# A change to a kernel

A Trainium2 kernel in Tile. Each change is traced through the code before it is run; then its result is given, and at the end why.

## The inputs

From the reference program:

~~~python
D_MODEL = 1024
BATCH = 1
SEQ = 512
DEPTH = 2
GRID_W = 64
CTX_LEN = 256
HEAD_DIM = 64
ROT_PER_AXIS = HEAD_DIM // 2
ROPE_THETA = 10000.0
GDN_HEADS = 8
GDN_DK = 64
GDN_DV = 64
GDN_CONV = 5
GDN_CHUNK = 64
GA_HEADS = 4
GA_KV = 2
WA_HEADS = 4
WA_KV = 2
WINDOW = 128
Q_BLOCK = 128
D_FF = 4 * D_MODEL
N_MOD = 6
RMS_EPS = 1e-6
A_QKV = GDN_HEADS * (2 * GDN_DK + GDN_DV)
A_Z = GDN_HEADS * GDN_DV
A_GATES = 2 * GDN_HEADS
B_QKV = (GA_HEADS + 2 * GA_KV) * HEAD_DIM
C_QKV = (WA_HEADS + 2 * WA_KV) * HEAD_DIM
D_IN = A_QKV + A_Z + 2 * A_GATES + B_QKV + C_QKV
D_MIX = GDN_HEADS * GDN_DV + GA_HEADS * HEAD_DIM + WA_HEADS * HEAD_DIM
kernel_name = "hybrid_gdn_gqa_swa_flow_block"
_drawn_inputs = setup_inputs
def setup_inputs(seed: int = 0) -> dict:
    key = jax.random.key(seed)
    ks = jax.random.split(key, 24)
    f32 = jnp.float32
    L = DEPTH
    def nrm(k, shape, scale):
        return jax.random.normal(k, shape, f32) * scale
    def gain(k, shape):
        return 1.0 + 0.02 * jax.random.normal(k, shape, f32)
    dt = jnp.exp(jax.random.uniform(ks[10], (L, 2, GDN_HEADS), f32, math.log(1e-3), math.log(1e-1)))
    return {
        "x": nrm(ks[0], (BATCH, SEQ, D_MODEL), 1.0),
        "c": nrm(ks[1], (BATCH, D_MODEL), 1.0),
        "ctx": nrm(ks[2], (BATCH, CTX_LEN, D_MODEL), 1.0),
        "c_ctx": nrm(ks[3], (D_MODEL,), 1.0),
        "w_mod": nrm(ks[4], (L, D_MODEL, N_MOD * D_MODEL), 0.5 * D_MODEL ** -0.5),
        "b_mod": nrm(ks[5], (L, N_MOD * D_MODEL), 0.01),
        "g_attn": gain(ks[6], (L, D_MODEL)),
        "w_in": nrm(ks[7], (L, D_MODEL, D_IN), D_MODEL ** -0.5),
        "gdn_conv_w": nrm(ks[8], (L, GDN_CONV, A_QKV), GDN_CONV ** -0.5),
        "gdn_a_log": jnp.log(jax.random.uniform(ks[9], (L, 2, GDN_HEADS), f32, 1.0, 16.0)),
        "gdn_dt_bias": dt + jnp.log(-jnp.expm1(-dt)),
        "gdn_norm_g": gain(ks[11], (L, GDN_DV)),
        "ga_q_norm_g": gain(ks[12], (L, HEAD_DIM)),
        "ga_k_norm_g": gain(ks[13], (L, HEAD_DIM)),
        "wa_q_norm_g": gain(ks[14], (L, HEAD_DIM)),
        "wa_k_norm_g": gain(ks[15], (L, HEAD_DIM)),
        "wa_sink": nrm(ks[16], (L, WA_HEADS), 1.0),
        "w_out": nrm(ks[17], (L, D_MIX, D_MODEL), D_MIX ** -0.5),
        "g_mlp": gain(ks[18], (L, D_MODEL)),
        "w_mlp_in": nrm(ks[19], (L, D_MODEL, D_FF), D_MODEL ** -0.5),
        "w_mlp_out": nrm(ks[20], (L, D_FF, D_MODEL), D_FF ** -0.5),
    }
def setup_inputs(seed=0):
    import zlib
    import numpy as np
    out = dict(_drawn_inputs(seed))
    spreads = {}
    factors = {'g_attn': 8.0,
     'gdn_norm_g': 8.0,
     'ga_q_norm_g': 8.0,
     'ga_k_norm_g': 8.0,
     'wa_q_norm_g': 8.0,
     'wa_k_norm_g': 8.0,
     'wa_sink': 8.0,
     'g_mlp': 4.515}
    for name, (base, spread) in spreads.items():
        noise = np.random.default_rng([zlib.crc32(name.encode()), seed]).standard_normal(out[name].shape)
        drawn = base * np.exp(spread * noise) if base else spread * noise
        out[name] = __import__('jax').numpy.asarray(drawn.astype(out[name].dtype))
    for name, factor in factors.items():
        out[name] = (out[name] * factor).astype(out[name].dtype)
    return out
~~~

## The kernel

This version passes the check below. Parts that the changes do not touch are left out, as marked.

~~~python
import math
from contextlib import ExitStack
import numpy as np
import concourse.bacc as bacc
import concourse.bass as bass
import concourse.tile as tile
from concourse import mybir
F32 = mybir.dt.float32
F32R = mybir.dt.float32r
I32 = mybir.dt.int32
AF = mybir.ActivationFunctionType
ALU = mybir.AluOpType
AX = mybir.AxisListType
P = 128
D = 1024
KT = 8
NL = 512
NC = 256
DEPTH = 2
UNITS = [(4, 5), (5, 4), (0, 3), (1, 2), (2, 1), (3, 0)]
H = 8
EPS = 1e-6
BASE = 16
GROUPS = [(1, 3, 5, 7), (9, 11), (13, 15)]
NEG = -1.0e30
SLOTS_G = 47
SLOTS_B = 13
RATIO = 1.5
ROUND = 300
BURST = 0
KEEP = 0.1
DIAG = 2
DPX = True
DPU = False
DPW = False
STAGGER = 3
WORKERS = 3
SCANPOS = 0
LATER = 0
KEEPP = 1
BANKS = {"pj": 4, "pa": 4}
_CONST = {}
def _constants():
    i = np.arange(128)
    m = i % 64
    same = (i // 64)[:, None] == (i // 64)[None, :]
    t, j = m[:, None], m[None, :]
    f = np.arange(64)[None, :]
    parts = [
        ("ident", np.eye(128)),
        ("ones", np.ones((128, 128))),
        ("same", same),
        ("bdb", (i // BASE)[:, None] == (i // BASE)[None, :]),
        ("inc", np.concatenate([t <= f, t >= f], 1)),
        ("blk", (t // BASE) == (f // BASE)),
        ("off", np.where((t // BASE) == (f // BASE), (t == f) - 1.0, 0.0)),
        ("dlt", (t % BASE) == np.arange(BASE)[None, :]),
        ("asel", np.concatenate([np.broadcast_to(((i % 24 // 6 == h) & (i < 48))[:, None], (128, 128)) for h in range(4)], 1)),
        ("aqt", (i % 6)[:, None] == np.arange(6)[None, :]),
        ("hsel", (i // 64)[:, None] == np.arange(2)[None, :]),
        ("eps", np.full((128, 1), EPS)),
        ("bandl", np.where(np.arange(128)[None, :] >= i[:, None], 0.0, NEG)),
        ("bandr", np.where(np.arange(128)[None, :] <= i[:, None], 0.0, NEG)),
    ]
    s = BASE
# ... lines 66 to 71 left out
    inv = np.float32(10000.0) ** (-np.arange(half, dtype=np.float32) / np.float32(half))
    tok = np.arange(NL)
    ar = (tok // 64).astype(np.float32)[:, None] * inv
    ac = (tok % 64).astype(np.float32)[:, None] * inv
# ... lines 76 to 80 left out
    at = 0
# ... lines 82 to 85 left out
_CONSTS = _constants()
NCONST = _CONST["Mle"][0]
_PAR = {}
# ... lines 89 to 93 left out
NPAR = _at
TM = [("Bq", 2080), ("Bkv", 2336), ("Cq", 2592), ("Ckv", 2848), ("z0", 1536), ("z1", 1792)]
def lay_out(inp):
    g = {k: np.asarray(v) for k, v in inp.items()}
    x = np.concatenate([g["x"][0], g["ctx"][0]], 0)
    out = {"xT": np.ascontiguousarray(x.T.reshape(KT, P, NL + NC).transpose(1, 0, 2))}
    c = np.stack([g["c"][0], g["c_ctx"]], 1)
    out["cT"] = np.ascontiguousarray(c.reshape(KT, P, 2).transpose(1, 0, 2))
    wm = g["w_mod"].reshape(DEPTH, KT, P, 3, 2, 1024)
    out["w_mod"] = np.ascontiguousarray(wm.transpose(0, 3, 1, 4, 2, 5))
    par = np.zeros((DEPTH, P, NPAR), np.float32)
    def put(name, a):
        o, w = _PAR[name]
        par[:, :, o:o + w] = a
    def fm(a, n):
        return a.reshape(DEPTH, n, P).transpose(0, 2, 1)
    def row(a):
        return np.broadcast_to(a.reshape(DEPTH, 1, -1), (DEPTH, P, a.size // DEPTH))
    put("g_attn", fm(g["g_attn"], 8))
    put("g_mlp", fm(g["g_mlp"], 8))
    put("b_mod", fm(g["b_mod"], 48))
    put("conv", g["gdn_conv_w"].reshape(DEPTH, 5, 12, P).transpose(0, 3, 2, 1).reshape(DEPTH, P, 60))
    put("a_log", row(g["gdn_a_log"]))
    put("dt", row(g["gdn_dt_bias"]))
    put("norm", row(g["gdn_norm_g"]))
    for n, q, k in (("gB", "ga_q_norm_g", "ga_k_norm_g"), ("gC", "wa_q_norm_g", "wa_k_norm_g")):
        put(n, row(np.concatenate([g[q]] * 4 + [g[k]] * 2, 1)))
    put("sink", row(g["wa_sink"]))
    out["par"] = par
    wi = g["w_in"].reshape(DEPTH, KT, P, -1)
    out["w_qkv"] = np.ascontiguousarray(
        wi[..., :1536].reshape(DEPTH, KT, P, 12, P).transpose(0, 3, 2, 1, 4)).reshape(DEPTH, 12, P, 1024)
    tm = [wi[..., o:o + 256].reshape(DEPTH, 2, 4, P, 256).transpose(0, 1, 3, 2, 4) for _, o in TM]
    out["w_tm"] = np.ascontiguousarray(np.stack(tm, 1)).reshape(DEPTH, 6, 2, P, 1024)
    out["w_gate"] = np.ascontiguousarray(wi[..., 2048:2080].transpose(0, 2, 1, 3)).reshape(DEPTH, P, 256)
    def slices(w, nk, nj):
        return np.ascontiguousarray(
            w.reshape(DEPTH, nk, KT, P, nj, P).transpose(0, 1, 4, 3, 2, 5)).reshape(DEPTH, nk, nj, P, 1024)
    out["w_out"] = slices(g["w_out"], 1, 8)
    out["w1"] = slices(g["w_mlp_in"], 1, 32)
    out["w2"] = slices(g["w_mlp_out"], 4, 8)
    out["consts"] = _CONSTS
    return out
class Model:
    def __init__(self, ctx, tc, nc, a, out, dbg=None, stop=None):
        self.tc, self.nc, self.a, self.out, self.dbg, self.stop = tc, nc, a, out, dbg or {}, stop
        self.n = 0
        pool = lambda name, bufs, **k: ctx.enter_context(tc.tile_pool(name=name, bufs=bufs, **k))
        self.cp = pool("cp", 1)
        self.gp = pool("gp", SLOTS_G)
        self.bp = pool("bp", SLOTS_B)
        self.sp = pool("sp", 3)
        self.wp = pool("wp", 3)
        self.pp = pool("pp", 4, space=bass.MemoryType.PSUM)
        self.dp = pool("dp", 1, space=bass.MemoryType.DRAM)
        self.filler = self.filler2 = None
        self.debt = self.keep = 0.0
        self.wlist, self.wready, self.wlive = [], [], 0
    def nm(self, s):
        self.n += 1
        return f"{s}_{self.n}"
    def g(self, s, dt=F32, shape=(P, 512)):
        return self.gp.tile(list(shape), dt, tag="g", name=self.nm(s))
    def b(self, s, dt=F32, shape=(P, 1024)):
        return self.bp.tile(list(shape), dt, tag="b", name=self.nm(s))
    def pair(self, s, n, src, pool=None):
        t = self.b(s, F32R, (P, 2, NL)) if n == NL else self.g(s, F32R, (P, 2, NC))
        self.split(t[:, 0, :], t[:, 1, :], src)
        return t[:, 0, :], t[:, 1, :]
    def w4(self, s, dt=F32R, shape=(P, 1024)):
        return self.wp.tile(list(shape), dt, tag="w4", bufs=6, name=self.nm(s))
    def dram(self, s, shape, dt=F32):
        return self.dp.tile(list(shape), dt, tag=f"{s}{self.l}", name=f"{s}{self.l}")
    def ps(self, s, shape=(P, 512), tag="pa"):
        return self.pp.tile(list(shape), F32, tag=tag, bufs=BANKS[tag], name=self.nm(s))
    def sm(self, s, cols, tag, bufs=None, dt=F32):
        return self.sp.tile([P, cols], dt, tag=tag, name=self.nm(s), **({"bufs": bufs} if bufs else {}))
    def C(self, name):
        o, w = _CONST[name]
        return self.cst[:, o:o + w]
    def par(self, name):
        o, w = _PAR[name]
        return self.pt[:, o:o + w]
    def dump_fm(self, name, y):
        if name in self.dbg and self.l == 0:
            for k in range(KT):
                for (o, n), (hi, lo) in zip(((0, NL), (NL, NC)), y[k]):
                    t = self.g("dbg")
                    self.tt(t[:, :n], hi.bitcast(F32), lo.bitcast(F32), ALU.add)
                    self.nc.sync.dma_start(self.dbg[name][:, k, o:o + n], t[:, :n])
    def dump(self, name, ap):
        if name in self.dbg and self.l == 0:
            self.nc.sync.dma_start(self.dbg[name], ap)
    def tt(self, out, a, b, op, eng=None):
        (eng or self.nc.vector).tensor_tensor(out, a, b, op=op)
    def mul(self, out, a, b, eng=None):
        self.tt(out, a, b, ALU.mult, eng)
    def act(self, out, x, f, **k):
        self.nc.scalar.activation(out, x, f, **k)
    def split(self, hi, lo, x):
        self.act(hi, x, AF.Copy)
        self.tt(lo, x, hi.bitcast(F32), ALU.subtract)
    def rsqrt(self, x, cols, scale, eps, mult=1.0, tag=""):
        nc = self.nc
        b = 3 if cols == 4 else 1
        v = self.sm("rv", cols, f"rv{cols}", b)
        y = self.sm("ry", cols, f"ry{cols}{tag}", b)
        t = self.sm("rt", cols, f"rt{cols}", b)
        nc.vector.tensor_scalar(v, x, scale, eps, op0=ALU.mult, op1=ALU.add)
        yi = y.bitcast(I32)
        nc.vector.tensor_scalar(yi, v.bitcast(I32), 1, None, op0=ALU.logical_shift_right)
        nc.vector.tensor_scalar(yi, yi, -1, 0x5F3759DF, op0=ALU.mult, op1=ALU.add)
        for it in range(3):
            last = it == 2
            self.mul(t, y, y)
            self.mul(t, t, v)
            c = mult if last else 1.0
            nc.vector.tensor_scalar(t, t, -0.5 * c, 1.5 * c, op0=ALU.mult, op1=ALU.add)
            self.mul(y, y, t)
        return y
    def mm3(self, ps, lh, ll, rh, rl, start, stop):
        mm = self.nc.tensor.matmul
        mm(ps, lh, rh, start=start, stop=False)
        mm(ps, lh, rl, start=False, stop=False)
        mm(ps, ll, rh, start=False, stop=stop)
    def stage(self, ap):
        st = self.wp.tile([P, 1024], F32, tag="wst", name=self.nm("wst"))
        self.nc.sync.dma_start(st, ap)
        return st
    def weight(self, ap):
        st = self.stage(ap)
        hi, lo = self.w4("whi"), self.w4("wlo")
        self.split(hi, lo, st)
        return hi, lo
    def ahead(self):
        while self.wlist and self.wlive < 3:
            self.wready.append(self.weight(self.wlist.pop(0)))
            self.wlive += 1
    def take(self):
        self.ahead()
        return self.wready.pop(0)
    def release(self):
        self.wlive -= 1
        self.ahead()
    def mod_steps(self, l):
        nc = self.nc
        mod = self.cp.tile([P, 2, 48], F32, tag=f"mod{l}", name=f"mod{l}")
        pm = self.cp.tile([P, NPAR], F32, tag="par", name=f"par{l}")
        nc.sync.dma_start(pm, self.a["par"][l])
        aa = self.cp.tile([P, 2, 2, 8], F32, tag=f"amul{l}", name=f"amul{l}")
        self.mods[l] = (mod, aa, pm)
        o, _ = _PAR["b_mod"]
        for r in range(3):
            ps = self.ps("modps", tag="pj")
            for k in range(KT):
                for hf in range(2):
                    st = self.stage(self.a["w_mod"][l, r, k, hf])
                    for q in range(2):
                        j = hf * 2 + q
                        nc.tensor.matmul(ps[32 * j:32 * j + 32, :], self.cs[:, k, :], st[:, q * 512:q * 512 + 512],
                                         start=k == 0, stop=k == KT - 1)
                    yield
            sb = self.g("modsb")
            self.act(sb, ps, AF.Copy)
            tp = self.ps("modtp", tag="pj")
            for b in range(4):
                nc.tensor.transpose(tp[:, b * P:(b + 1) * P], sb[:, b * P:(b + 1) * P], self.C("ident"))
            v = tp.rearrange("p (b j s) -> p b j s", b=4, j=4)
            bm = pm[:, o + r * 16:o + r * 16 + 16].rearrange("p (j b) -> p b j", j=4)
            for cond in range(2):
                ov = mod[:, cond, r * 16:r * 16 + 16].rearrange("p (j b) -> p b j", j=4)
                self.tt(ov, v[:, :, :, cond], bm, ALU.add)
            for w, (sc, gn) in enumerate(((8, "g_attn"), (32, "g_mlp"))):
                if sc // 16 == r:
                    go, _ = _PAR[gn]
                    for cond in range(2):
                        nc.vector.scalar_tensor_tensor(aa[:, w, cond, :], mod[:, cond, sc:sc + 8], 1.0,
                                                       pm[:, go:go + 8], op0=ALU.add, op1=ALU.mult)
            yield
    def pump(self, n=1):
        for _ in range(n):
            if self.filler is not None:
                try:
                    next(self.filler)
                except StopIteration:
                    self.filler = None
    def drain(self):
        while self.filler is not None:
            self.pump()
    def norm_begin(self, with_ctx):
        self.nacc = None
        self.nctx = with_ctx
    def norm_add(self, k):
        first = self.nacc is None
        if first:
            self.nacc = (self.g("nal"), self.g("nac") if self.nctx else None)
        for acc, x, n in ((self.nacc[0], self.xl[k], NL), (self.nacc[1], self.xc[k], NC)):
            if acc is None:
                continue
            if first:
                self.act(acc[:, :n], x, AF.Square)
            else:
                t = self.g("nsq")
                self.act(t[:, :n], x, AF.Square)
                self.tt(acc[:, :n], acc[:, :n], t[:, :n], ALU.add)
    def norm_end(self, l, w):
        nc = self.nc
        mod, aa, _ = self.mods[l]
        r = []
        for acc, n in zip(self.nacc, (NL, NC)):
            if acc is None:
                r.append(None)
                continue
            ps = self.ps("nps")
            nc.tensor.matmul(ps[:, :n], self.C("ones"), acc[:, :n], start=True, stop=True)
            rt = self.g("nr")
            self.act(rt[:, :n], ps[:, :n], AF.Ln, scale=1.0 / D, bias=self.C("eps"))
            self.act(rt[:, :n], rt[:, :n], AF.Exp, scale=-0.5)
            r.append(rt)
        y = []
        for k in range(KT):
            row = []
            for cond, (x, n, rt) in enumerate(((self.xl[k], NL, r[0]), (self.xc[k], NC, r[1]))):
                if rt is None:
                    continue
                t = self.g("ny")
                self.mul(t[:, :n], x, rt[:, :n])
                nc.vector.tensor_scalar(t[:, :n], t[:, :n], aa[:, w, cond, k:k + 1],
                                        mod[:, cond, 24 * w + k:24 * w + k + 1], op0=ALU.mult, op1=ALU.add)
                row += [self.pair("y", n, t[:, :n])]
            if len(row) == 1:
                row.append(None)
            y.append(row)
        return y
    def fm_steps(self, w, src, with_ctx=True, order=range(KT)):
        out = []
        hi, lo = w
        for i, n in ((0, NL), (1, NC))[:2 if with_ctx else 1]:
            ps = self.ps("pf", tag="pj")
            for q, k in enumerate(order):
                self.mm3(ps[:, :n], hi[:, k * P:k * P + P], lo[:, k * P:k * P + P], *src[k][i], q == 0, q == KT - 1)
                yield 1.25 * n
            out.append(ps)
        return out if with_ctx else (out[0], None)
    def all_of(self, steps):
        try:
            while True:
                next(steps)
        except StopIteration as e:
            return e.value
    def fm_slice(self, *a):
        return self.all_of(self.fm_steps(*a))
    def layer(self, l):
        nc = self.nc
        last = l == DEPTH - 1
        self.l, self.last = l, last
        _, _, self.pt = self.mods[l]
        y = self.norm_end(l, 0)
        self.dump_fm("y", y)
        self.wlist = [self.a["w_qkv"][l, s] for s in self.kvq_order(0)]
        tm = lambda i: [self.a["w_tm"][l, i, q] for q in range(2)]
        self.wlist += tm(4) + tm(0) + tm(1)
        self.wlist += [self.a["w_qkv"][l, s] for s in self.kvq_order(1)]
        self.wlist += tm(2) + tm(3) + tm(5)
        self.ahead()
        self.gates(y)
        self.kvq_begin()
        self.all_of(self.gdn_kvq(y, 0))
        self.mixf = {}
        self.filler2 = self.side(y)
        del y
        for _ in self.gdn_steps():
            self.feed(ROUND)
        if self.filler2 is not None:
            self.all_of(self.filler2)
        self.filler2 = None
        mix = []
        for k in range(KT):
            f = self.mixf[k]
            mix.append([self.pair("mx", NL, f[0]), None if last else self.pair("mx", NC, f[1])])
        self.mixf = None
        self.dump_fm("mix", mix)
        self.norm_begin(not last)
        mod, _, _ = self.mods[l]
        self.load_x(not last)
        for j in range(KT):
            w = self.weight(self.a["w_out"][l, 0, j])
            pl, pc = self.fm_slice(w, mix, not last, (4, 5, 6, 7, 0, 1, 2, 3))
            self.residual(j, pl, pc, mod, 16)
            self.norm_add(j)
        del mix
        y = self.norm_end(l, 1)
        if l == 0 and "xa" in self.dbg:
            for k in range(KT):
                nc.sync.dma_start(self.dbg["xa"][:, k, :NL], self.xl[k])
                nc.sync.dma_start(self.dbg["xa"][:, k, NL:], self.xc[k])
        if not last:
            self.filler = self.mod_steps(l + 1)
        self.mlp(y)
        if l == 0 and "x1" in self.dbg:
            for k in range(KT):
                nc.sync.dma_start(self.dbg["x1"][:, k, :NL], self.xl[k])
                nc.sync.dma_start(self.dbg["x1"][:, k, NL:], self.xc[k])
    def side(self, y):
        yield from self.tm_z(y, 0)
        HB = yield from self.tm_heads(y, 0, "B")
        yield from self.gdn_kvq(y, 1)
        HC = yield from self.tm_heads(y, 2, "C")
        yield from self.tm_z(y, 1)
        del y
        yield from self.attention(HB, False, 4)
        yield from self.attention(HC, True, 6)
        while self.filler is not None:
            self.pump()
            yield 1700
    def feed(self, ns):
        self.debt -= ns * RATIO
        self.keep -= ns * KEEP
        if self.debt < -BURST:
            self.keep = min(self.keep, self.debt)
        while self.keep < 0 and self.filler2 is not None:
            try:
                p = self.tc.cur_priority
                self.tc.cur_priority = p + LATER
                c = next(self.filler2)
                self.tc.cur_priority = p + (self.tc.cur_priority - p - LATER if KEEPP else 0)
                self.keep += c
                self.debt += c
            except StopIteration:
                self.filler2 = None
        self.keep = max(self.keep, 0) if self.keep > 0 else self.keep
        if self.filler2 is None:
            self.debt = self.keep = 0.0
    def load_x(self, ctx):
        nc = self.nc
        self.xl, self.xc = [], []
        for k in range(KT):
            x = self.g("xl")
            nc.scalar.dma_start(x, self.xsrc[:, k, 0:NL])
            self.xl.append(x)
            if ctx:
                if k % 2 == 0:
                    x2 = self.g("xc", F32, (P, 2, NC))
                    nc.scalar.dma_start(x2, self.xsrc[:, k:k + 2, NL:])
                self.xc.append(x2[:, k % 2, :])
            else:
                self.xc.append(None)
    def residual(self, j, pl, pc, mod, off):
        nc = self.nc
        nc.vector.scalar_tensor_tensor(self.xl[j], pl, mod[:, 0, off + j:off + j + 1], self.xl[j],
                                       op0=ALU.mult, op1=ALU.add)
        if pc is not None:
            nc.vector.scalar_tensor_tensor(self.xc[j], pc[:, :NC], mod[:, 1, off + j:off + j + 1], self.xc[j],
                                           op0=ALU.mult, op1=ALU.add)
    def mlp(self, y):
        nc = self.nc
        l, last = self.l, self.last
        mod, _, _ = self.mods[l]
        if not last:
            self.xsrc2 = self.dp.tile([P, KT, NL], F32, tag=f"xs{l}", name=f"xs{l}")
        for q in range(4):
            hid = []
            for s in range(KT):
                w = self.weight(self.a["w1"][l, 0, q * KT + s])
                pl, pc = self.fm_slice(w, y, not last)
                row = []
                for ps, n in ((pl, NL), (pc, NC)):
                    if ps is None:
                        row.append(None)
                        continue
                    r = self.g("hr")
                    self.act(r[:, :n], ps[:, :n], AF.Relu)
                    if n == NL:
                        hi, lo = self.g("hh", F32R), self.g("hl", F32R)
                    else:
                        both = self.g("hc", F32R, (P, 2, NC))
                        hi, lo = both[:, 0, :], both[:, 1, :]
                    self.act(hi, r[:, :n], AF.Square)
                    self.mul(r[:, :n], r[:, :n], r[:, :n])
                    self.tt(lo, r[:, :n], hi.bitcast(F32), ALU.subtract)
                    row.append((hi, lo))
                hid.append(row)
                self.pump()
            if q == 3:
                self.drain()
                self.norm_begin(True)
            for j in range(KT):
                w = self.weight(self.a["w2"][l, q, j])
                pl, pc = self.fm_slice(w, hid, not last)
                self.residual(j, pl, pc, mod, 40)
                if q == 3:
                    if last:
                        nc.sync.dma_start(self.out[:, j, :], self.xl[j])
                    else:
                        nc.scalar.dma_start(self.xsrc2[:, j, :], self.xl[j])
                        self.norm_add(j)
                self.pump()
    def gates(self, y):
        nc = self.nc
        st = self.g("gst", F32, (P, 256))
        nc.sync.dma_start(st, self.a["w_gate"][self.l])
        wg = self.g("gw", F32R, (P, KT, 64))
        sv = st.rearrange("p (k c) -> p k c", k=KT)
        self.split(wg[:, :, 0:32], wg[:, :, 32:64], sv)
        tp = self.ps("gtp")
        for (n, base, i) in ((NL, 0, 0), (NC, 4, 1)):
            ps = self.ps("gps")
            for k in range(KT):
                for q in range(2):
                    nc.tensor.matmul(ps[:64, :n], wg[:, k, :], y[k][i][q], start=k == 0 and q == 0,
                                     stop=k == KT - 1 and q == 1)
            sb = self.g("gsb")
            self.act(sb[:64, :n], ps[:64, :n], AF.Copy)
# ... lines 507 to 513 left out
        for u, ts in enumerate(UNITS):
            for d, t in enumerate(ts):
                w = lambda ap: ap.rearrange("p (b e h) -> p b e h", b=2, e=2)[:, :, d, :]
                self.tt(w(raw[:, u]), w(v[:, t, 0:32]), w(v[:, t, 32:64]), ALU.add, (nc.vector, nc.gpsimd)[d])
        gt = self.sp.tile([P, 8, 6, 16], F32, tag="gates", name=self.nm("gates"), bufs=1)
        beta, g, bh, beg, ege, gc = (gt[:, i] for i in range(6))
        ec, eg = (gt[:, 6 + i].rearrange("p t c -> p (t c)").rearrange("p (s h) -> p s h", h=8) for i in range(2))
        scr = self.g("gscr", F32, (P, 3, 6, 16))
# ... lines 522 to 526 left out
        nc.vector.tensor_scalar(sa, sa, 1.0, None, op0=ALU.add)
        nc.vector.reciprocal(beta, sa)
        nc.vector.tensor_scalar(bh, beta, 0.5, None, op0=ALU.mult)
        ea = self.sm("ea", 16, "ea")
        self.act(ea, self.par("a_log"), AF.Exp)
        bc = lambda ap: ap.unsqueeze(1).broadcast_to([P, 6, 16])
        self.tt(vv, raw[:, :, 16:32], bc(self.par("dt")), ALU.add)
        self.act(e, vv, AF.Abs)
        self.act(e, e, AF.Exp, scale=-1.0)
        nc.vector.tensor_scalar(u, e, 2.0, None, op0=ALU.add)
        nc.vector.reciprocal(u, u)
        self.mul(u, u, e)
        self.mul(e, u, u)
        nc.vector.tensor_scalar(lg, e, 1.0 / 15, None, op0=ALU.mult)
        for n in (13, 11, 9, 7, 5, 3):
            nc.vector.scalar_tensor_tensor(lg, lg, 1.0 / n, e, op0=ALU.add, op1=ALU.mult)
        nc.vector.scalar_tensor_tensor(lg, lg, 1.0, u, op0=ALU.add, op1=ALU.mult)
        nc.vector.tensor_scalar(lg, lg, 2.0, None, op0=ALU.mult)
        nc.vector.scalar_tensor_tensor(lg, vv, 0.0, lg, op0=ALU.max, op1=ALU.add)
        nc.vector.scalar_tensor_tensor(g, lg, -1.0, bc(ea), op0=ALU.mult, op1=ALU.mult)
        ps = self.ps("gcp")
        pv = ps[:, :384].rearrange("p (a t c) -> p a t c", a=4, t=6)
        mk = self.g("masks")
        nc.scalar.dma_start(mk, self.a["consts"][:, NCONST:NCONST + 512])
        for i in range(4):
            d = i % 2
            nc.tensor.matmul(pv[:, i, :, 0:8], mk[:, i * P:i * P + P], g[:, :, 8 * d:8 * d + 8], start=True, stop=True)
        for i in range(2):
            nc.vector.tensor_copy(gc[:, :, 8 * i:8 * i + 8], pv[:, i, :, 0:8])
            self.act(egc[:, :, 8 * i:8 * i + 8], pv[:, i, :, 0:8], AF.Exp)
            self.act(ege[:, :, 8 * i:8 * i + 8], pv[:, 2 + i, :, 0:8], AF.Exp)
        for c in range(2):
            ps2 = self.ps("glp")
            nc.tensor.matmul(ps2[:, :96], self.C("ones")[64 * c:64 * c + 64, :],
                             g[64 * c:64 * c + 64].rearrange("p t c -> p (t c)"), start=True, stop=True)
            self.act(egl[c].rearrange("p t c -> p (t c)"), ps2[:, :96], AF.Exp)
        self.mul(beg, beta, egc)
        for d in range(2):
            for i in range(2):
                c = self.chunk_of(i, d)[1]
                r, q = slice(64 * c, 64 * c + 64), slice(64 * d, 64 * d + 64)
                nc.gpsimd.tensor_copy(ec[r, i::2, :], egc[r, :, 8 * d:8 * d + 8])
                nc.gpsimd.tensor_copy(eg[q, i::2, :], egl[c][q, :, 8 * d:8 * d + 8])
        self.G = dict(g=g, beta=beta, bh=bh, beg=beg, ege=ege, gc=gc)
        self.ec, self.eg = ec, eg
        self.dump("g", g)
        self.dump("beta", beta)
    def tm_slice(self, y, ctx, use):
        ws = [self.take() for _ in range(2)]
        nt = 3 if ctx else 2
        for tp in range(nt):
            ps = self.ps("tm", (P, 2, 256), "pj")
            for e in range(2):
                for k in range(KT):
                    hi, lo = ws[k // 4]
                    wsl = slice((k % 4) * 256, (k % 4) * 256 + 256)
                    if tp < 2:
                        yh, yl = y[k][0]
                        o = (2 * tp + e) * P
                    else:
                        yh, yl = y[k][1]
                        o = e * P
                    self.mm3(ps[:, e, :], yh[:, o:o + P], yl[:, o:o + P], hi[:, wsl], lo[:, wsl], k == 0, k == KT - 1)
                    if tp == nt - 1 and e == 1 and k in (3, 7):
                        self.release()
                    yield 320
            yield from use(tp, ps)
    def tm_heads(self, y, i0, nm):
        nc = self.nc
        qd, kd = self.dram("q" + nm, (P, 4, 6, P)), self.dram("k" + nm, (P, 2, 2, NL + NC))
        vd = self.dram("v" + nm, (P, 6, P))
        rope = self.g("rope")
        nc.sync.dma_start(rope, self.a["consts"][:, NCONST + 512:NCONST + 1024])
        rv = rope.rearrange("p (a t f) -> p a t f", a=2, t=4)
        gn = self.par("g" + nm).rearrange("p (h d) -> p h d", h=6)
        ident = self.C("ident")
        for part in range(2):
            np_ = 2 if self.last and part == 0 else 3
            nh = 4 if part == 0 else 2
            g1 = gn[:, 4 * part:4 * part + nh, :]
            ss = self.sm("ss", 24, "ss24")
            st = []
            def use(tp, ps):
                t = self.g("hd", F32, (P, 2, 256))
                self.act(t, ps, AF.Copy)
                v = t[:, :, 0:64 * nh].rearrange("p e (h d) -> p e h d", d=64)
                sq = self.g("hsq", F32, (P, 2, nh, 64))
                self.act(sq, v, AF.Square)
                nc.vector.tensor_reduce(ss[:, 2 * nh * tp:2 * nh * tp + 2 * nh].rearrange("p (e h) -> p e h", e=2), sq,
                                        axis=AX.X, op=ALU.add)
                if part == 1:
                    nc.sync.dma_start(vd[:, 2 * tp:2 * tp + 2, :], t[:, :, 128:256])
                st.append(t)
                yield 100
# ... lines 621 to 623 left out
            for tp in range(np_):
                v = st[tp][:, :, 0:64 * nh].rearrange("p e (h d) -> p e h d", d=64)
                bc = lambda ap: ap.broadcast_to([P, 2, nh, 64])
                self.mul(v, v, bc(r[:, tp].unsqueeze(3)))
                self.mul(v, v, bc(g1.unsqueeze(1)), nc.gpsimd)
                if tp < 2:
                    a, b = self.g("ra", F32, (P, 2, nh, 64)), self.g("rb", F32, (P, 2, nh, 64))
                    self.mul(a, v, bc(rv[:, 0, 2 * tp:2 * tp + 2, :].unsqueeze(2)), nc.gpsimd)
                    for e in range(2):
# ... lines 633 to 635 left out
                        for s in range(2):
                            self.mul(b4[:, :, :, s, :], v4[:, :, :, 1 - s, :],
                                     s4[:, :, s, :].unsqueeze(1).broadcast_to([P, nh, 2, 16]))
                    self.tt(v, a, b, ALU.add)
                if part == 0:
                    for e in range(2):
# ... lines 642 to 649 left out
                        self.act(qt, ps, AF.Copy)
                        nc.sync.dma_start(qd[:, :, t, :], qt.bitcast(F32).rearrange("p (h n) -> p h n", h=4))
                        yield 430
                    continue
                for e in range(2):
# ... lines 655 to 663 left out
                    self.act(kt, ps, AF.Copy)
                    nc.sync.dma_start(kd[:, :, :, t * P:(t + 1) * P], kt.bitcast(F32).rearrange("p (s v n) -> p s v n", s=2, v=2))
                    yield 430
        return qd, kd, vd
    def tm_z(self, y, part):
        nc = self.nc
        if part == 0:
            self.zd = self.dram("zd", (P, 6, 512))
        gain = self.par("norm").unsqueeze(1).broadcast_to([P, 8, 64])
        def use(tp, ps):
            o = self.g("zt", F32, (P, 2, 256))
            self.act(o, ps, AF.Tanh, scale=0.5)
            nc.vector.scalar_tensor_tensor(o, o, 1.0, ps, op0=ALU.add, op1=ALU.mult)
            ov = o.rearrange("p e (h d) -> p (e h) d", h=4)
            self.mul(ov, ov, gain, nc.gpsimd)
            nc.sync.dma_start(self.zd[:, 2 * tp:2 * tp + 2, part * 256:part * 256 + 256], o)
            yield 100
        yield from self.tm_slice(y, not self.last, use)
        self.zready[part] = True
    def attention(self, heads, window, row):
# ... lines 684 to 686 left out
        va, vb = self.g("va", F32, (P, 4, P)), self.g("vb", F32, (P, 2, P))
        nc.sync.dma_start(va, vd[:, 0:4, :])
        nc.sync.dma_start(vb, vd[:, 4:6, :])
        V = [va[:, t, :] for t in range(4)] + [vb[:, t, :] for t in range(2)]
        ql = []
        for hp in range(2):
            qt = self.w4("qT", F32R, (P, 2, 512))
            nc.sync.dma_start(qt.bitcast(F32).rearrange("p h (t n) -> p h t n", t=4), qd[:, 2 * hp:2 * hp + 2, 0:4, :])
            ql += [qt[:, 0, :], qt[:, 1, :]]
        if not self.last:
            qt = self.w4("qT", F32R, (P, 4, NC))
            nc.sync.dma_start(qt.bitcast(F32).rearrange("p h (t n) -> p h t n", t=2), qd[:, :, 4:6, :])
            qc = [qt[:, h, :] for h in range(4)]
        q_of = lambda h, t: ql[h][:, t * P:t * P + P] if t < 4 else qc[h][:, (t - 4) * P:(t - 3) * P]
        kT = [[None, None], [None, None]]
        for s in range(2):
            kl, kc = self.w4("kl", F32R, (P, 2, 512)), self.g("kc", F32R, (P, 2, NC))
            nc.sync.dma_start(kl.bitcast(F32), kd[:, s, :, 0:NL])
            nc.sync.dma_start(kc.bitcast(F32), kd[:, s, :, NL:])
            for v in range(2):
                kT[s][v] = (kl[:, v, :], kc[:, v, :])
# ... lines 708 to 711 left out
        stat = self.sp.tile([P, 2, 4, 6], F32, tag="stat", name=self.nm("stat"), bufs=2)
        if self.last:
            nc.gpsimd.memset(stat, 1.0)
        for hp in range(2):
            for qt in range(4 if self.last else 6):
# ... lines 717 to 724 left out
                pls = []
                pcx = self.ps("sc", (P, 2, NC), "pj")
                for e in range(2):
                    q = q_of(2 * hp + e, qt)
                    if nk:
# ... lines 730 to 734 left out
                        if window:
                            if qt > 0:
                                self.tt(pl[:, 0:P], pl[:, 0:P], self.C("bandl"), ALU.add)
                            if qt < 3:
                                self.tt(pl[:, nk - P:nk], pl[:, nk - P:nk], self.C("bandr"), ALU.add)
                        nc.vector.tensor_reduce(m[:, e:e + 1], pl[:, :nk], axis=AX.X, op=ALU.max)
                    for s in range(2):
                        nc.tensor.matmul(pcx[:, e, :], q, kT[s][hp][1], start=s == 0, stop=s == 1)
                nc.vector.tensor_reduce(m[:, 2:4], pcx, axis=AX.X, op=ALU.max)
                if nk:
                    self.tt(m[:, 2:4], m[:, 2:4], m[:, 0:2], ALU.max)
                if window:
                    self.tt(m[:, 2:4], m[:, 2:4], s8[:, 2 * hp:2 * hp + 2], ALU.max)
                nm_, tot = stat[:, 0, 2 * hp:2 * hp + 2, qt], stat[:, 1, 2 * hp:2 * hp + 2, qt]
                nc.vector.tensor_scalar(nm_, m[:, 2:4], -0.125, None, op0=ALU.mult)
# ... lines 750 to 757 left out
                if window:
                    self.tt(sm[:, 4:6], nm_, self.par("sink")[:, 2 * hp:2 * hp + 2], ALU.add)
                    self.act(sm[:, 4:6], sm[:, 4:6], AF.Exp)
                    self.tt(sm[:, 2:4], sm[:, 2:4], sm[:, 4:6], ALU.add)
                if nk:
                    self.tt(tot, sm[:, 2:4], sm[:, 0:2], ALU.add)
                else:
                    nc.vector.tensor_copy(tot, sm[:, 2:4])
                yield 1300
        lg = self.sm("alg", 24, "alg", 2)
        self.act(lg.rearrange("p (h t) -> p h t", h=4), stat[:, 1], AF.Ln)
        self.tt(lg, stat[:, 0].rearrange("p h t -> p (h t)"), lg, ALU.subtract)
        nc.vector.tensor_scalar(lg, lg, 8.0, None, op0=ALU.mult)
        hl = self.sm("ahl", 48, "ahl", 2, F32R)
        self.split(hl[:, 0:24], hl[:, 24:48], lg)
        pt = self.ps("rtp")
        nc.tensor.transpose(pt[:48, :P], hl.bitcast(F32), ident)
        rl, rc = self.g("rl", F32R), self.g("rc", F32R, (P, NC))
        for r, t0, cnt in ((rl, 0, 4), (rc, 4, 2))[:1 if self.last else 2]:
            self.mul(r[:48].rearrange("p (t n) -> p t n", t=cnt), pt[:48, :P].unsqueeze(1).broadcast_to([48, cnt, P]),
# ... lines 778 to 781 left out
        for hp in range(2):
            mf = self.g("mf")
            if hp == 0 and not self.last:
                mc = self.g("mfc", F32, (P, 2, NC))
            self.mixf[row + hp] = (mf, None if self.last else mc[:, hp, :])
            for i in range(1 if self.last else 2):
# ... lines 788 to 791 left out
                for kt in kts:
                    a, b = (max(0, kt - 1), min(4, kt + 2)) if window and kt < 4 else (0, nq)
                    o, n = slice(a * P, b * P), (b - a) * P
                    ko = slice((kt % 4) * P, (kt % 4) * P + P)
                    for e in range(2):
# ... lines 797 to 800 left out
                        nc.tensor.matmul(ps[:, :n], asel[:48, h * P:h * P + P], rr[:48, o], start=False, stop=True)
                        if window and kt < 4:
                            if kt > 0:
                                self.tt(ps[:, 0:P], ps[:, 0:P], self.C("bandl"), ALU.add)
                            if kt < 3:
                                self.tt(ps[:, n - P:n], ps[:, n - P:n], self.C("bandr"), ALU.add)
                        pe = self.g("pe")
                        self.act(pe[:, :n], ps[:, :n], AF.Exp, scale=0.125)
# ... lines 809 to 814 left out
    def kvq_order(g):
        return [b + 2 * g + i for b in (4, 0, 8) for i in range(2)]
    def conv(self, y, s, al, ac):
# ... lines 818 to 821 left out
        cw = self.par("conv")[:, 5 * s:5 * s + 5]
        for ps, acc, n in ((pl, al, NL), (pc, ac, NC)):
            if ps is None:
                continue
# ... lines 826 to 835 left out
    def kvq_begin(self):
        self.kqv = self.dram("kqv", (P, 2, 6, 6, P))
        self.kready, self.zready = [False] * 2, [False] * 2
    def gdn_kvq(self, y, g):
        nc = self.nc
        for w, b in enumerate((4, 0, 8)):
            ctx = w != 1 or not self.last
            al = [self.g("cl") for _ in range(2)]
            ac = self.g("cc", F32, (P, 2, NC)) if ctx else None
            for i in range(2):
                yield from self.conv(y, b + 2 * g + i, al[i], ac[:, i, :] if ctx else None)
            if w < 2:
                srcs = al + ([ac.rearrange("p a n -> p (a n)")] if ctx else [])
                rt = []
                for x in srcs:
# ... lines 851 to 853 left out
                    nc.tensor.matmul(ps, self.C("same"), r, start=True, stop=True)
                    self.act(r, ps, AF.Ln, scale=0.25, bias=self.C("eps"))
                    rt.append(r)
                    yield 860
                for x, r in zip(srcs, rt):
                    self.act(r, r, AF.Exp, scale=-0.5)
                    nc.vector.scalar_tensor_tensor(x, x, 0.5 if w == 0 else 1.0 / 16, r, op0=ALU.mult, op1=ALU.mult)
            for i in range(2):
                nc.sync.dma_start(self.kqv[:, g, 0:4, 2 * w + i, :], al[i].rearrange("p (t n) -> p t n", t=4))
                if ctx:
                    nc.sync.dma_start(self.kqv[:, g, 4:6, 2 * w + i, :], ac[:, i, :].rearrange("p (t n) -> p t n", t=2))
        self.kready[g] = True
    def pre(self, u, g):
        nc = self.nc
        G = self.G
        mm = nc.tensor.matmul
        ident, hsel = self.C("ident"), self.C("hsel")
        need_q = not (self.last and u < 2)
        h0 = 4 * g
        half = [slice(0, 64), slice(64, 128)]
        dh = lambda ap: ap.rearrange("p (d h n) -> p d h n", d=2, h=4)
        n8 = lambda ap: ap.rearrange("p (a n) -> p a n", n=64)
        gate = lambda nm: (G[nm][:, u].rearrange("p (d h) -> p d h", d=2)[:, :, h0:h0 + 4].unsqueeze(3)
                           .broadcast_to([P, 2, 4, 64]))
        mask = lambda nm: (self.C(nm).rearrange("p (d n) -> p d n", d=2).unsqueeze(2).broadcast_to([P, 2, 4, 64]))
        def diag(src, use=True):
            if not DIAG or not use:
                return None
            o = self.b("bd", F32, (P, 8, 2, 64))
            for c in range(2):
                self.act(o[:, :, c, :], n8(src), AF.Copy, scale=hsel[:, c:c + 1])
            return o.rearrange("p a c n -> p a (c n)")
        def dmm(out, lhsT, rhs, bd):
            if bd is None:
                return pmm(out, lhsT, rhs)
            for i in range(16):
                c, n = (i // 8, i % 8) if DIAG == 1 else (i % 2, i // 2)
                mm(n8(out)[half[c], n], bd[:, n, 64 * c:64 * c + 64], n8(rhs)[:, n], start=True, stop=True)
                if i % 4 == 3:
                    self.feed(320)
        def pmm(out, lhsT, rhs):
            for n in range(8):
                for c in range(2):
                    mm(n8(out)[half[c], n], n8(lhsT)[half[c], n], n8(rhs)[half[c], n], start=True, stop=True)
                if n % 2:
                    self.feed(320)
# ... lines 900 to 903 left out
        for d, t in enumerate(UNITS[u]):
            k = self.g("kq", F32, (P, 4, P))
            nc.sync.dma_start(k if need_q else k[:, 0:2, :], self.kqv[:, g, t, 0:4 if need_q else 2, :])
            nc.sync.dma_start(vf[:, d], self.kqv[:, g, t, 4:6, :])
            kq.append(k)
        rhs = self.g("r")
# ... lines 910 to 912 left out
        E = self.g("E")
        self.tt(dh(E), gate("gc"), dh(pa), ALU.subtract)
        self.act(E, E, AF.Abs)
        self.act(E, E, AF.Exp, scale=-1.0)
        yield
        K, V = self.g("K"), self.g("V")
# ... lines 919 to 935 left out
        Eb = self.g("Eb")
        self.mul(dh(Eb), dh(E), gate("beta"), nc.gpsimd)
        if need_q:
            self.mul(dh(E), dh(E), mask("inc"), nc.gpsimd)
        L = self.g("L")
        for e in range(2):
            self.mul(dh(L)[:, :, e::2], kk[e][:, :, :, 0, :], dh(Eb)[:, :, e::2])
        AT = None
        if need_q:
            AT = self.g("AT")
# ... lines 946 to 956 left out
        nc.vector.tensor_reduce(lc, lblk.rearrange("p (a b j) -> p a j b", a=8, b=nb), axis=AX.X, op=ALU.add)
        self.tt(lc, lc, dl.unsqueeze(1).broadcast_to([P, 8, BASE]), ALU.add)
        Ld = diag(L)
        lc = Lc.rearrange("p (d h j) -> p d h j", d=2, h=4)
# ... lines 961 to 978 left out
        inv = self.sm("inv", 8 * BASE, "inv", WORKERS)
# ... lines 980 to 989 left out
        X, XT = self.g("X"), self.g("XT")
# ... lines 991 to 998 left out
        while s < 64:
            pt = self.ps("T")
            dmm(pt, L, XT, Ld)
            T = self.g("T")
# ... lines 1003 to 1005 left out
            dmm(py, X, T, Xd)
            self.tt(XT, XT, py, ALU.subtract)
            if s < 32:
                X = self.g("X")
# ... lines 1010 to 1020 left out
        U = self.g("U")
# ... lines 1022 to 1041 left out
    def chunk_of(step, d):
        return UNITS[step // 2][d], step % 2 if d == 0 else 1 - step % 2
    def scan(self, g, steps):
        for st in steps:
            while (st // 2, g) not in self.PRE:
                yield
            yield from self.scan_step(g, st)
            if st % 2:
                del self.PRE[st // 2, g]
    def scan_step(self, g, st):
# ... lines 1052 to 1055 left out
        where = [self.chunk_of(st, d) for d in range(2)]
        need_o = not (self.last and st < 4)
        S = self.S[g]
        v4 = lambda ap: ap.rearrange("p (h n) -> p h n", h=4)
        b4 = lambda ap: ap.unsqueeze(2).broadcast_to([P, 4, 64])
        pre = self.PRE[st // 2, g]
        HD = [(h, d) for h in range(4) for d in range(2)]
        if need_o and st % 2 == 0:
            q = self.g("q", F32, (P, 2, 4, 64))
            for d, (t, c) in enumerate(where):
# ... lines 1066 to 1144 left out
    def mix_rows(self, g, fin, i):
        ts, n = (((0, 1, 2, 3), NL), ((4, 5), NC))[i]
        if i == 1:
            mc = self.g("mfc", F32, (P, 2, NC))
        for s in range(2):
            ps = self.ps("otp")
            for q, t in enumerate(ts):
                self.nc.tensor.transpose(ps[:, q * P:(q + 1) * P], fin[t][:, s * P:(s + 1) * P], self.C("ident"))
            f = self.g("mf") if i == 0 else mc[:, s, :]
            self.act(f, ps[:, :n], AF.Copy)
            self.mixf.setdefault(2 * g + s, [None, None])[i] = f
    def turns(self, *gens):
        gens = list(gens)
        while gens:
            for g in list(gens):
                try:
                    next(g)
                except StopIteration:
                    gens.remove(g)
            yield
# ... lines 1165 to 1184 left out
        def worker(i):
            for _ in range(STAGGER * i):
                yield
            while todo:
                yield from self.pre(*todo.pop(0))
        def scans():
            for g in range(2):
                yield from self.scans(g)
# ... lines 1193 to 1196 left out
    def run(self):
        nc = self.nc
        self.cst = self.cp.tile([P, NCONST], F32, tag="cst", name="cst")
        ct = self.cp.tile([P, KT, 2], F32, tag="ct", name="ct")
# ... lines 1201 to 1204 left out
        self.cs = self.cp.tile([P, KT, 32], F32, tag="cs", name="cs")
        nc.vector.memset(self.cs, 0.0)
        th = self.cp.tile([P, KT, 2], F32, tag="cth", name="cth")
# ... lines 1208 to 1221 left out
_INS = ["xT", "cT", "consts", "par", "w_mod", "w_qkv", "w_tm", "w_gate", "w_out", "w1", "w2"]
def kernel(**inputs):
    from concourse.bass_utils import run_bass_kernel_spmd
    arrays = lay_out(inputs)
    nc = bacc.Bacc("TRN2", target_bir_lowering=False, num_devices=1)
    aps = {n: nc.dram_tensor(n, arrays[n].shape, F32, kind="ExternalInput").ap() for n in _INS}
    out = nc.dram_tensor("out", (P, KT, NL), F32, kind="ExternalOutput").ap()
    with tile.TileContext(nc) as tc:
        with ExitStack() as ctx:
            Model(ctx, tc, nc, aps, out).run()
    r = run_bass_kernel_spmd(nc, [arrays], core_ids=[0])
    got = r.results[0]["out"]
    return np.ascontiguousarray(got.transpose(2, 1, 0)).reshape(1, NL, D)
~~~

## The check

Each version is built for the chip and then run in the instruction-level simulator with its race detector on. The run must end, and the outputs must be finite and agree with the reference within bounds. A version can fail by a data race, a semaphore race, a deadlock, NaN or inf, wrong values, a read of memory that it has not written, or a refusal by the build. The simulator fills memory that was never written with NaN and refuses most reads of bytes that still belong to an earlier tile. Tile gives a tile its slot at its first write; tiles of one tag take their slots in the order in which the code first writes them, while other ready work may be reordered; a deadlock over slots is found when the kernel is built. The race detector takes semaphore waits and drains, with what follows from them, as order. Queue order serves between TensorE's matmuls and transposes, except in the row-tile case below; on another engine it does not order a compute instruction's write after an earlier compute instruction's read, whatever the distance. It also counts as data races, when nothing orders them, two engines on one PSUM bank and 32-partition quadrant, reads included; two matmuls from different row tiles of one tiling mode into one bank and quadrant; and two Pool instructions in which different Q7 cores both read or both write the same 16 partitions, the cores being counted from each operand's start partition. A wait on an engine's compute instruction covers its earlier compute instructions. Most reads of SBUF or PSUM bytes last written under another tensor's name are refused, padding included.

## Change 1, to the kernel above

~~~diff
--- before.py
+++ after.py
@@ -23,7 +23,7 @@
 BASE = 16
 GROUPS = [(1, 3, 5, 7), (9, 11), (13, 15)]
 NEG = -1.0e30
-SLOTS_G = 47
+SLOTS_G = 40
 SLOTS_B = 13
 RATIO = 1.5
 ROUND = 300
~~~

### Trace

1. The diff has one hunk. `SLOTS_G = 47` becomes `SLOTS_G = 40`. The name is used in `self.gp = pool("gp", SLOTS_G)`, so the number of slots of tag "g" falls by seven. Each slot is sized by the largest tile of the tag, (P, 512) F32, which is 2 KiB per partition. No shape, index, PSUM bank or instruction is altered.

2. Space: the pool goes from 94 KiB to 80 KiB per partition, so it shrinks. A refusal for lack of space cannot come from this.

3. The question is therefore whether some phase must hold more than 40 tiles of tag "g" at once. Every such tile comes from `self.gp.tile(list(shape), dt, tag="g", ...)`, and a half-size tile such as (P, 2, NC) still takes a whole slot. A slot returns only after the last accessor of its tile. The scan phase (`pre`, `scan_step`, `gdn_steps`) and much of `attention` have lines left out, so no total is formed there. The MLP phase is printed in full.

4. What is live on entry to `mlp` in layer 0, where `last` is False:
   - `load_x(True)` makes `x = self.g("xl")` for k = 0..7, which is 8 slots. It makes `x2 = self.g("xc", F32, (P, 2, NC))` only when `k % 2 == 0`, which is 4 slots. The sum is 12.
   - These 12 stay live. `residual` reads and writes `self.xl[j]` and `self.xc[j]` in every q of `mlp`, and after j = 7 of q = 0 three more rounds follow.

5. `y = self.norm_end(l, 1)` calls `self.pair("y", n, t[:, :n])`. For n == NL the pair uses `self.b(...)`, so 8 tiles go to the other pool and cost nothing here. For n = 256 it uses `self.g(s, F32R, (P, 2, NC))`, one slot per k, so 8 slots. The accumulators `nal`, `nac` and the two `nr` tiles end with `norm_end`, as do the `ny` tiles.

6. Is `y` still needed during `mlp`? `pl, pc = self.fm_slice(w, y, not last)` runs for each s of each q, with the context half included in layer 0. The last read is at q = 3, s = 7. So the 8 context tiles of `y` are held through q = 0, 1 and 2. The running total is 20.

7. Hidden tiles, by hand for q = 0. Each s makes `hi, lo = self.g("hh", F32R), self.g("hl", F32R)` for the latent rows and `both = self.g("hc", F32R, (P, 2, NC))` for the context. That is 3 persistent slots, plus `r = self.g("hr")` in passing.
   - After s = 0: 20 + 3 = 23.
   - After s = 3: 20 + 12 = 32.
   - After s = 5: 20 + 18 = 38.
   - At s = 6 the latent half wants `hr`, `hh`, `hl`: 39, 40, 41. The third does not fit.

8. Could an earlier hidden tile free its slot by then? The readers are `pl, pc = self.fm_slice(w, hid, not last)` for j = 0..7, and `fm_steps` accumulates over `order=range(KT)`, so j = 0 already needs `hid[7]`. `hid[0]` is last read at j = 7. No hidden tile can be released before all 24 exist. The requirement is 12 + 8 + 24 = 44 slots, above 40 even with no `hr`.

9. Could the order of work help? Reordering ready instructions does not alter it: the 12 x tiles wait for residuals that need the w2 matmuls, the 8 y tiles wait for later q, and the 24 hidden tiles wait for the w2 matmuls. These need `hid[7]`, which waits for a slot. This is a cycle on every schedule.

10. The count against the passing constant: 44 plus one `hr` is 45, and `modsb` from the filler makes 46, within 47. So the old constant fits this phase with one slot to spare, which agrees with the count.

11. Remaining places, briefly. At q = 3 `y` is gone by the w2 loop: 12 + 24 + `nal`, `nac`, `nsq` is 39, which fits. In layer 1 there is no context in `y` or `hid`: 8 + 16 + `hr` is well below 40. The `w_out` phase holds 12 of x, 8 context tiles of `mix` and three for the norm, which fits too.

12. The finding: layer 0's MLP needs at least 44 slots of tag "g" at q = 0 and the pool has 40. Nothing frees them, so the slot allocation should come to a halt when the kernel is built. No race or wrong value would be met before that, since nothing runs. The left-out scan lines could at most halt it earlier in the same way. The forecast is a deadlock over slots.

Verdict before the run: it deadlocks (chance of passing: 3 in 100).

### Result

The version deadlocked.

~~~text
DeadlockException: Deadlock detected!
Tile inv_2784_16262 (needed by I-16263, InstTensorCopy from kernel.py::981) is waiting for a slot of tag 'inv' of pool 'sp' (bufs=3); all of that tag's slots are held by inv_2514_14804, inv_2552_14977, inv_2608_15230.
Tile hl_1892_10163 (needed by I-10166, InstTensorTensor from kernel.py::188) is waiting for a slot of tag 'g' of pool 'gp' (bufs=40); all of that tag's slots are held by hc_1827_9726, hc_1839_9804, hc_1850_9877, hc_1861_9950, hc_1872_10023, hc_1883_10096, hh_1824_9719, hh_1836_9797, hh_1847_9870, hh_1858_9943, hh_1869_10016, hh_1880_10089, hh_1891_10162, hl_1825_9720, hl_1837_9798, hl_1848_9871, hl_1859_9944, hl_1870_10017, hl_1881_10090, hr_1890_10160, xc_1715_9022, xc_1718_9028, xc_1721_9034, xc_1724_9040, xl_1714_9020, xl_1716_9024, xl_1717_9026, xl_1719_9030, xl_1720_9032, xl_1722_9036, xl [cut]
Tile pf_1910_10256 (needed by I-10257, InstMatmult from kernel.py::216) is waiting for a slot of tag 'pj' of pool 'pp' (bufs=4); all of that tag's slots are held by modps_1828_9734, pf_1889_10135, pf_1899_10183, pf_1900_10208.
Tile whi_1926_10438 (needed by I-10440, InstActivation from kernel.py::192) is waiting for a slot of tag 'w4' of pool 'wp' (bufs=6); all of that tag's slots are held by whi_1908_10252, whi_1914_10314, whi_1920_10376, wlo_1909_10253, wlo_1915_10315, wlo_1921_10377.
Tile wst_1942_10618 (needed by I-10619, InstDMACopy from kernel.py::221) is waiting for a slot of tag 'wst' of pool 'wp' (bufs=3); all of that tag's slots are held by wst_1925_10436, wst_1931_10498, wst_1937_10560.
If the tiles on a line above must be live at the same time, raise bufs= for their tag or give some of them another tag.
  line 1229, in kernel: with tile.TileContext(nc) as tc:
~~~

## Trying a fix

Steps 7 and 8 found this fault: the line for tag 'g' (bufs=40, list cut) has `hl_1892` waiting behind seven `hh`, six `hl`, six `hc` and one `hr`. The repair must shorten that list; pool "bp" has five slots beside the eight `y` pairs.

~~~diff
--- before.py
+++ after.py
@@ -464,5 +464,8 @@
                     r = self.g("hr")
                     self.act(r[:, :n], ps[:, :n], AF.Relu)
-                    if n == NL:
+                    if n == NL and s < 5:
+                        both = self.b("hb", F32R, (P, 2, NL))
+                        hi, lo = both[:, 0, :], both[:, 1, :]
+                    elif n == NL:
                         hi, lo = self.g("hh", F32R), self.g("hl", F32R)
                     else:
~~~

Five latent pairs move to tag "b", so tag "g" needs 12 + 8 + 8 + 6 = 34, with `hr` and `modsb` 36, under 40. Tag "b" is then exactly full, 8 + 5 = 13, and total space does not grow. The next q reuses those five after the w2 reads. The main risk is layer 1's scan, whose lines are partly left out; layer 0's scan got through with 40 slots, which makes a second deadlock less likely. Chance of passing: 85 in 100.

The patched version passed the check.

The run confirms that every phase fits 40 slots of tag "g" and 13 of tag "b"; it was not run on a chip. The patch cures the fault and keeps the change whole, giving up the spare "b" slots during `mlp`. "with `hr` and `modsb` 36" is false: the two do not meet at the peak, which is 35. Raising `SLOTS_B` alone would mend nothing, since the tiles that lack slots are of tag "g".

## Why change 1 failed

The rule comes from the message: tiles live at once need that many slots of their tag. Before the change, the 47 slots of `SLOTS_G` protected these lines. No order of work replaces them, since `self.fm_slice(w, hid, not last)` reads all eight rows of `hid` even for j = 0.

On a chip. The build stops while the instructions are being ordered, so no program exists and nothing reaches a chip.

The trace in hindsight. The forecast was right. Steps 6 to 8 decided it, and step 7 named the very tile.

Step 10 is false in "`modsb` from the filler makes 46". `modsb` comes at the 17th pump, after 16 yields, and q = 0 pumps only 8 + 8 = 16 times; it falls in q = 1 after s = 0. Later ones fall at pumps 34 and 51, after s = 1 of q = 2 and s = 2 of q = 3. At the peak, s = 7, the need is 20 + 21 + `hh` + `hl` + `hr` + `hc` = 45, so 47 leaves two to spare.

Step 3 is false in calling (P, 2, NC) half-size: 2 x 256 F32 is 2 KiB per partition, which fills the slot. The count of one slot each is right all the same. Step 3 set the scan and attention phases aside because of left-out lines; the patched version passes with 40 slots, so those phases fit in both layers, though their peak use is not shown.

To carry over. When a change lowers the slot count of a shared tag, look for the phases that must hold the most tiles of it at once, such as one where a later read needs a whole list of tiles before any can be released. Add up what is live across that point, counting a tile smaller than the slot as a whole slot.
